# A change to a kernel

A Trainium2 kernel in Tile for eight cores. Each change is traced through the code before it is run; then its result is given, and at the end why.

## The inputs

From the reference program:

~~~python
D_MODEL = 1024
BATCH = 1
SEQ = 512
DEPTH = 1
CHUNK = 64
Q_BLOCK = 128
FOX_HEADS = 8
FOX_HEAD_DIM = 64
FOX_WIDTH = FOX_HEADS * FOX_HEAD_DIM
DIFF_HEADS = 4
DIFF_HALF_DIM = 64
DIFF_HEAD_DIM = 2 * DIFF_HALF_DIM
DIFF_WIDTH = DIFF_HEADS * DIFF_HEAD_DIM
MIX_WIDTH = FOX_WIDTH + DIFF_WIDTH
IN_COLS = 3 * FOX_WIDTH + FOX_HEADS + 3 * DIFF_WIDTH
PEER_HEADS = 8
PEER_N_KEYS = 128
PEER_N_EXPERTS = PEER_N_KEYS * PEER_N_KEYS
PEER_HALF_DIM = 128
PEER_QUERY_DIM = 2 * PEER_HALF_DIM
PEER_TOPK = 16
PEER_TOKEN_BLOCK = 128
RMS_EPS = 1e-6
kernel_name = "hybrid_fox_diffattn_peer_block"
_drawn_inputs = setup_float32
def setup_float32(seed: int = 0) -> dict:
    key = jax.random.key(0)
    ks = jax.random.split(key, 17)
    f32 = jnp.float32
    n = lambda k, shape, sc: jax.random.normal(k, shape, f32) * sc
    return {
        "x": n(ks[0], (BATCH, SEQ, D_MODEL), 1.0),
        "norm1_g": 1.0 + n(ks[1], (DEPTH, D_MODEL), 0.02),
        "w_in": n(ks[2], (DEPTH, D_MODEL, IN_COLS), D_MODEL ** -0.5),
        "b_f": 2.5 + n(ks[3], (DEPTH, FOX_HEADS), 0.5),
        "lambda_q1": n(ks[4], (DEPTH, DIFF_HALF_DIM), 0.1),
        "lambda_k1": n(ks[5], (DEPTH, DIFF_HALF_DIM), 0.1),
        "lambda_q2": n(ks[6], (DEPTH, DIFF_HALF_DIM), 0.1),
        "lambda_k2": n(ks[7], (DEPTH, DIFF_HALF_DIM), 0.1),
        "subln_g": 1.0 + n(ks[8], (DEPTH, DIFF_HEAD_DIM), 0.02),
        "w_out": n(ks[9], (DEPTH, MIX_WIDTH, D_MODEL), MIX_WIDTH ** -0.5),
        "norm2_g": 1.0 + n(ks[10], (DEPTH, D_MODEL), 0.02),
        "peer_w_q": n(ks[11], (DEPTH, D_MODEL, PEER_HEADS * PEER_QUERY_DIM), D_MODEL ** -0.5),
        "peer_sub_keys": n(ks[12], (DEPTH, PEER_HEADS, 2, PEER_N_KEYS, PEER_HALF_DIM), PEER_HALF_DIM ** -0.5),
        "peer_u": n(ks[13], (DEPTH, PEER_N_EXPERTS, D_MODEL), D_MODEL ** -0.5),
        "peer_v": n(ks[14], (DEPTH, PEER_N_EXPERTS, D_MODEL), 0.5),
        "final_g": 1.0 + n(ks[15], (D_MODEL,), 0.02),
    }
def setup_float32(seed=0):
    import zlib
    import numpy as np
    out = dict(_drawn_inputs(seed))
    spreads = {}
    factors = {}
    for name, (base, spread) in spreads.items():
        noise = np.random.default_rng([zlib.crc32(name.encode()), seed]).standard_normal(out[name].shape)
        drawn = base * np.exp(spread * noise) if base else spread * noise
        out[name] = __import__('jax').numpy.asarray(drawn.astype(out[name].dtype))
    for name, factor in factors.items():
        out[name] = (out[name] * factor).astype(out[name].dtype)
    return out
def setup_inputs():
    return {k: jnp.asarray(v).astype(jnp.bfloat16) for k, v in setup_float32(0).items()}
~~~

## The kernel

This version passes the check below. Parts that the changes do not touch are left out, as marked.

~~~python
from concourse import mybir
import concourse.bass as bass
import ml_dtypes
import numpy as np
ALU = mybir.AluOpType
AF = mybir.ActivationFunctionType
BF = mybir.dt.bfloat16
F32 = mybir.dt.float32
U32 = mybir.dt.uint32
EPS = 1e-6
BIG = 3e38
NEG = -1e30
ALL = [list(range(8))]
RECTS = ((0, 1, 16), (1, 2, 8), (2, 4, 5), (4, 8, 3), (8, 16, 1))
NCAND = sum((b - a) * n for a, b, n in RECTS)
def input_shard_spec():
    s = ("core_a", "core_b", "hbm")
    return {
        "b_f": (None, s),
        "w_out": (None, None, s),
        "norm2_g": (None, s),
        "peer_w_q": (None, None, s),
        "peer_sub_keys": (None, s, None, None, None),
        "peer_u": (None, s, None),
        "peer_v": (None, s, None),
    }
def _consts():
    bf = ml_dtypes.bfloat16
    t = np.arange(128)
    tri = np.where(t[None, :] >= t[:, None], -8.0, 0.0).astype(np.float32)
    neg = np.where(np.arange(128)[None, :] > np.arange(128)[:, None], NEG, 0.0).astype(bf)
    u = np.arange(128) % 16
    s = np.arange(128) // 16
    sel = np.zeros((128, 8, 128), np.float32)
    for k in range(8):
        for p in range(128):
            sel[p, k, 16 * k + p % 16] = 1.0
    exp8 = (s[None, :] == np.arange(8)[:, None]).astype(bf)
    dbias = np.zeros((8, 128, 768), np.float16)
    for r in range(8):
        head, par = r // 2, r % 2
        slope = 2.0 ** (-2 * (head + 1))
        for tile, off, n in ((par, 0, 256), (3 - par, 256, 512)):
            q = tile * 128 + np.arange(128)[:, None]
            k = np.arange(n)[None, :]
            b = -8.0 * slope * np.abs(q - k)
            dbias[r, :, off:off + n] = np.where(k // 64 <= q // 64, b, -60000.0)
    m2 = (u[:, None] == u[None, :]).astype(np.float32) / 1024.0
    cb = np.zeros((128, 384), bf)
    cb[:, 0:128] = np.eye(128)
    cb[:, 128:256] = neg
    cb[0:8, 256:384] = exp8
    return dict(cb=cb, tri=tri, m2=m2, sel=sel.astype(bf), dbias=dbias)
def kernel(tc, ins, outs):
    with tc.manual_schedule():
        _kernel(tc, ins, outs)
def _kernel(tc, ins, outs):
    nc = tc.nc
    V, S, T, P = nc.vector, nc.scalar, nc.tensor, nc.gpsimd
    dram = {k: nc.inline_tensor(v, name="c_" + k) for k, v in _consts().items()}
    X = mybir.AxisListType.X
    def exchange(dst, src, pat, rearrange=False, **kw):
        with tc.collective(replica_groups=ALL, shared_outs=[dst], sems=1) as cc:
            kw["rearrange" if rearrange else "repeat"] = pat
            inc = cc.remote_dma_broadcast_einops(dst, src, remote_sem=cc.sems[0], **kw)
            cc.wait_inc(cc.sems[0], inc, acquire=[dst])
    AG = "R p f -> S p R f"
    with tc.sbuf_pool(name="sb", bufs=1) as sb, tc.psum_pool(name="ps", bufs=1) as ps:
        cnt = [0]
        def bank(tag="a", bufs=4, shape=(128, 512), dt=F32):
            cnt[0] += 1
            return ps.tile(list(shape), dt, name=f"ps{cnt[0]}", tag=tag, bufs=bufs)
# ... lines 73 to 88 stand in the diff
        rows = sb.tile([10, 128], BF, name="rows")
        S.dma_start(rows[0:8, :], ins["norm1_g"][0].rearrange("(k p) -> k p", p=128))
        P.dma_start(rows[8:9, :], ins["norm2_g"][0:1, :])
        P.dma_start(rows[9:10, :], ins["subln_g"][0:1, :])
        lamr = sb.tile([1, 4, 64], BF, name="lamr")
        for i, k in enumerate(("lambda_q1", "lambda_k1", "lambda_q2", "lambda_k2")):
            P.dma_start(lamr[:, i, :], ins[k][0:1, :])
        bfr = sb.tile([1, 1], BF, name="bfr")
        P.dma_start(bfr[:], ins["b_f"][0:1, :])
        fg8 = sb.tile([8, 128], BF, name="fg8")
        P.dma_start(fg8[:], ins["final_g"].rearrange("(k p) -> k p", p=128))
        W = sb.tile([128, 8, 577], BF, name="W", tag="w9", bufs=2)
        w = ins["w_in"][0]
        for o, src, n in ((0, pid * 64, 64), (64, pid * 64 + 512, 64), (384, pid * 64 + 1024, 64),
                          (448, (pid // 2) * 128 + 2568, 128), (576, pid + 1536, 1),
                          (256, (pid // 2) * 128 + 2056, 128), (128, (pid // 2) * 128 + 1544, 128)):
            nc.sync.dma_start(W[:, :, o:o + n], w[:, bass.ds(src, n)].rearrange("(k p) c -> p k c", p=128))
        tri = sb.tile([128, 128], F32, name="tri")
        nc.sync.dma_start(tri[:], dram["tri"][:, :])
        dbias = sb.tile([128, 768], mybir.dt.float16, name="dbias", tag="eqb", bufs=2)
        nc.sync.dma_start(dbias[:], dram["dbias"][bass.ds(pid, 1)].rearrange("a p f -> (a p) f"))
        dmask = sb.tile([128, 768], F32, name="dmask", tag="eq", bufs=2)
# ... lines 111 to 128 stand in the diff
        Vt = [sb.tile([128, 4, 1024], BF, name=f"Vt{r}", tag="uv", bufs=5) for r in range(4)]
        def load_v(r):
            if r == 0:
                V.memset(Vt[0][:, :, 0:1], 0.0)
            for j in range(4):
                i = r * 4 + j
                nc.sync.dma_start(Vt[r][:, j, :], ins["peer_v"][0][i * 128:(i + 1) * 128, :])
# ... lines 136 to 143 stand in the diff
        V.memset(epst[:], EPS)
        pv = V.partition_id()
        iotj = sb.tile([128, 128, 16], BF, name="iotj")
        P.iota(iotj[:], [[1, 128], [0, 16]], base=0, channel_multiplier=0, allow_small_or_imprecise_dtypes=True)
        iotc = sb.tile([128, NCAND, 16], BF, name="iotc")
        P.iota(iotc[:], [[1, NCAND], [0, 16]], base=0, channel_multiplier=0, allow_small_or_imprecise_dtypes=True)
        pt = bank("s", 2)
# ... lines 151 to 162 stand in the diff
        sq = big("sq")
# ... lines 164 to 170 stand in the diff
            for k in range(8):
                T.matmul(rbp[:, sl], lhsT=ones[:], rhs=sq[:, k, sl], start=(k == 0), stop=(k == 7))
        for k in range(8):
            if k % 3 == 2:
# ... lines 175 to 194 stand in the diff
        for i in range(2):
            V.tensor_tensor(lj[:, i, :], lamr[:, 2 * i, :], lamr[:, 2 * i + 1, :], ALU.mult)
        V.tensor_reduce(l2[:], lj[:], X, ALU.add)
        S.activation(l2[:], l2[:], AF.Exp)
        V.scalar_tensor_tensor(lv[:, 0:1], l2[:, 0:1], 0.8 - 0.6, l2[:, 1:2], ALU.add, ALU.subtract)
# ... lines 200 to 220 stand in the diff
        S.activation(az[:], az[:], AF.Ln, bias=1.0)
        lf = sb.tile([128, 7], F32, name="lf")
        V.scalar_tensor_tensor(lf[:, 0:4], zf[:], 0.0, az[:], ALU.min, ALU.subtract)
        V.tensor_scalar(lf[:, 4:5], lf[:, 0:1], -8.0, None, ALU.mult)
        for i in (1, 2):
            V.scalar_tensor_tensor(lf[:, 4 + i:5 + i], lf[:, i:i + 1], -8.0, lf[:, 3 + i:4 + i], ALU.mult, ALU.add)
# ... lines 227 to 291 stand in the diff
            V.tensor_tensor(s2[:, 3:4], s2[:, 2:3], lam, ALU.mult)
# ... lines 293 to 391 stand in the diff
            d = st_[qq]
            sc = scs[qq // 2][:, qq % 2]
            m = sb.tile([128, 2, 16], F32, name=f"m{qq}", tag="m", bufs=2)
            ix = sb.tile([128, 2, 16], U32, name=f"ix{qq}", tag="ix", bufs=2)
            tmp = sb.tile([128, 2, 128], F32, name=f"tm{qq}", tag="tm", bufs=2)
            for p in range(2):
                V.max(m[:, p, 0:8], sc[:, p, :])
            for p in range(2):
                V.match_replace(tmp[:, p, :], m[:, p, 0:8], sc[:, p, :], -BIG)
            for p in range(2):
                V.max_index(ix[:, p, 0:8], m[:, p, 0:8], sc[:, p, :])
            for p in range(2):
                V.max(m[:, p, 8:16], tmp[:, p, :])
            for p in range(2):
                V.max_index(ix[:, p, 8:16], m[:, p, 8:16], tmp[:, p, :])
            ca = small("ca", NCAND, bufs=2)
            ce = small("ce", NCAND, bufs=2)
            cd = sb.tile([128, 2, 16], F32, name=f"cd{qq}", tag="cd", bufs=2)
            def rects(eng, dst, src):
                o = 0
                for a, b, n in RECTS:
                    eng.tensor_tensor(dst[:, o:o + (b - a) * n].rearrange("p (a n) -> p a n", n=n),
                                      src[:, 0, a:b].unsqueeze(2).to_broadcast([128, b - a, n]),
                                      src[:, 1, 0:n].unsqueeze(1).to_broadcast([128, b - a, n]), ALU.add)
                    o += (b - a) * n
            rects(V, ca, m)
            V.tensor_scalar(cd[:, 0, :], ix[:, 0, :], 128.0, None, ALU.mult)
            V.tensor_copy(cd[:, 1, :], ix[:, 1, :])
            rects(P, ce, cd)
            tv = small("tv", 16, bufs=2)
            ti = small("ti", 16, U32, 2)
            ca2 = small("ca2", NCAND, bufs=2)
            V.max(tv[:, 0:8], ca[:])
            V.match_replace(ca2[:], tv[:, 0:8], ca[:], -BIG)
            V.max_index(ti[:, 0:8], tv[:, 0:8], ca[:])
            V.max(tv[:, 8:16], ca2[:])
            dd = sb.tile([128, 4, 16], F32, name=f"d{qq}", tag="d", bufs=2)
            V.max_index(ti[:, 8:16], tv[:, 8:16], ca2[:])
            V.tensor_scalar(dd[:, 0, :], tv[:], tv[:, 0:1], None, ALU.subtract)
            S.activation(dd[:, 1, :], dd[:, 0, :], AF.Tanh, scale=rc2[:, qq:qq + 1])
            tf = small("tf", 16, BF, 2)
            V.tensor_copy(tf[:], ti[:])
            eq = sb.tile([128, NCAND, 16], BF, name=f"eq{qq}", tag="eqb", bufs=2)
            V.tensor_tensor(eq[:], iotc[:], tf[:].unsqueeze(1).to_broadcast([128, NCAND, 16]), ALU.is_equal)
            ep = sb.tile([128, NCAND, 16], F32, name=f"ep{qq}", tag="eq", bufs=2)
            P.tensor_tensor(ep[:], eq[:], ce[:].unsqueeze(2).to_broadcast([128, NCAND, 16]), ALU.mult)
            z = small("z", 2, bufs=2)
            pk = sb.tile([128, 3, 16], BF, name=f"pk{qq}", tag="pk", bufs=2)
            V.tensor_scalar(dd[:, 2, :], dd[:, 1, :], -1.0, 1.0, ALU.mult, ALU.add)
            V.reciprocal(dd[:, 2, :], dd[:, 2, :])
            V.scalar_tensor_tensor(dd[:, 3, :], dd[:, 1, :], 1.0, dd[:, 2, :], ALU.add, ALU.mult, accum_out=z[:, 0:1])
            V.reciprocal(z[:, 1:2], z[:, 0:1])
            V.tensor_scalar(pk[:, 2, :], dd[:, 3, :], z[:, 1:2], None, ALU.mult)
            d.update(ep=ep, pk=pk)
        def route_b(qq):
            ep, pk = st_[qq]["ep"], st_[qq]["pk"]
            code = small("co", 16, U32, 2)
            with nc.allow_low_precision(reason="one nonzero integer below 2**14 per row"):
                V.tensor_reduce(code[:], ep[:].rearrange("p c k -> p k c"), X, ALU.add)
            ij = sb.tile([128, 2, 16], U32, name=f"ij{qq}", tag="ij", bufs=2)
            V.tensor_scalar(ij[:, 0, :], code[:], 7, None, ALU.logical_shift_right)
            V.tensor_scalar(ij[:, 1, :], code[:], 127, None, ALU.bitwise_and)
            V.tensor_copy(pk[:, 0:2, :], ij[:])
        def send_routes(qq):
            tp = bank("g", 2, (128, 4, 128), BF)
            T.transpose(tp[0:48, 0, :], st_[qq]["pk"][:].rearrange("p a b -> p (a b)"), ident)
            pkT = sb.tile([48, 128], BF, name=f"pkT{qq}", tag="pkT", bufs=2)
            S.activation(pkT[:], tp[0:48, 0, :], AF.Copy)
            own = sb.tile([128, 3, 16], BF, name=f"own{qq}", tag="own", bufs=2)
            exchange(own[:].rearrange("p a b -> p (a b)"), pkT[:], "R (w k) (S u) -> S (R k) (w u)", True, sizes=dict(u=16, k=16))
            st_[qq]["own"] = own
        def onehots(qq):
            own = st_[qq]["own"]
            def bc(i):
                return own[:, i, :].unsqueeze(1).to_broadcast([128, 128, 16])
            AB = sb.tile([128, 2, 128, 16], BF, name=f"AB{qq}", tag="w9", bufs=2)
            A, B = AB[:, 0], AB[:, 1]
            V.tensor_tensor(A, iotj[:], bc(0), ALU.is_equal)
            V.tensor_tensor(B, iotj[:], bc(1), ALU.is_equal)
            V.tensor_tensor(A, A, bc(2), ALU.mult)
            st_[qq]["AB"] = (A, B)
        def gates(qq, cs):
            A, B = st_[qq]["AB"]
            if 0 in cs:
                st_[qq]["Gs"] = sb.tile([128, 128, 16], BF, name=f"Gs{qq}", tag="Gs", bufs=2)
            Gs = st_[qq]["Gs"]
            for c in cs:
                gp = bank("g", 2, (128, 4, 128))
                for u in range(4):
                    T.matmul(gp[:, u, :], lhsT=B[:, :, c * 4 + u], rhs=A[:, :, c * 4 + u], start=True, stop=True)
                S.activation(Gs[:, :, c * 4:(c + 1) * 4], gp[:].rearrange("p u i -> p i u"), AF.Copy)
            if 3 in cs:
                Gr = sb.tile([128, 8, 256], BF, name=f"Gr{qq}", tag="Gr", bufs=4)
                exchange(Gr[:], Gs[:].rearrange("p (c i) u -> p c (i u)", c=8), "R p S f -> S p R f", True)
                st_[qq]["Gr"] = Gr
        hid = [big("hid0"), big("hid1")]
        def hidden(i):
            hh = bank()
            for k in range(8):
                T.matmul(hh[:], lhsT=UT[i // 4][:, k, (i % 4) * 128:(i % 4 + 1) * 128], rhs=hnT[:, k, :], start=(k == 0), stop=(k == 7))
            S.activation(hid[i // 8][:, i % 8, :], hh[:], AF.Gelu)
        def gate_hidden(qq, z):
            gv = st_[qq]["Gr"][:].rearrange("p R (i u) -> p i R u", u=16)
            hv = hid[z][:, :, qq * 128:(qq + 1) * 128].rearrange("p i (R u) -> p i R u", R=8)
            V.tensor_tensor(hv, hv, gv[:, z * 8:(z + 1) * 8], ALU.mult)
        def residual():
            htp = bank()
            for qq in range(4):
                T.transpose(htp[:, qq * 128:(qq + 1) * 128], hs[:, qq * 128:(qq + 1) * 128], identf[:])
            hts = f2("hts")
            S.activation(hts[:], htp[:], AF.Copy)
            hown = sb.tile([128, 4, 128], F32, name="hown")
            exchange(hown[:].rearrange("p a b -> p (a b)"), hts[:], "R (S u) f -> S (R u) f", True, sizes=dict(u=16))
            return hown
        def outputs(qq, half):
            sl = slice(qq * 128, (qq + 1) * 128)
            hl = slice(half * 512, (half + 1) * 512)
            if half == 0:
                st_[qq]["os"] = f2("os", (128, 1024), BF)
                st_[qq]["rv"] = f2("rv", (128, 1024), BF)
            osb, rv = st_[qq]["os"], st_[qq]["rv"]
            ov = bank()
            for i in range(16):
                T.matmul(ov[:], lhsT=hid[i // 8][:, i % 8, sl], rhs=Vt[i // 4][:, i % 4, hl], start=(i == 0), stop=(i == 15))
            S.activation(osb[:, hl], ov[:], AF.Copy)
            if qq == 3:
                exchange(rv[:, hl], osb[:, hl], "R (S u) d -> S (R u) d", True, sizes=dict(u=16))
            elif half == 1:
                exchange(rv[:], osb[:], "R (S u) d -> S (R u) d", True, sizes=dict(u=16))
        def finish_a(qq):
            rv = st_[qq]["rv"]
            pr = bank("s", 2)
            for s in range(8):
                T.matmul(pr[:, 0:128], lhsT=sel[:, s, :], rhs=rv[:, s * 128:(s + 1) * 128], start=(s == 0), stop=(s == 7))
            h2 = small("h2", 128, bufs=2)
            V.tensor_tensor(h2[:], pr[:, 0:128], hown[:, qq, :], ALU.add)
            s2 = small("s2", 2, bufs=2)
            jk = small("jk", 128, bufs=2)
            S.activation(jk[:], h2[:], AF.Square, accum_out=s2[:, 0:1])
            st_[qq].update(h2=h2, s2=s2)
        def finish_b(qq):
            sl = slice(qq * 128, (qq + 1) * 128)
            h2, s2 = st_[qq]["h2"], st_[qq]["s2"]
            pm = bank("s", 2)
            T.matmul(pm[:, 0:1], lhsT=m2[:], rhs=s2[:, 0:1], start=True, stop=True)
            rstd_of(s2[:, 1:2], pm[:, 0:1], 1.0)
            y = small("y", 128, BF, 2)
            V.scalar_tensor_tensor(y[:], h2[:], s2[:, 1:2], fgs[:], ALU.mult, ALU.mult)
            yg = f2("yg", (128, 1024), BF)
            exchange(yg[:], y[:], "R (s u) d -> S (R u) (s d)", sizes=dict(u=16))
            nc.sync.dma_start(outs[0][0][sl, :], yg[:])
        scores(0)
        scores(1)
        fgp = bank("g", 2)
        T.matmul(fgp[:, 0:128], lhsT=exp8, rhs=fg8[:], start=True, stop=True)
        fgs = sb.tile([128, 128], F32, name="fgs")
        S.activation(fgs[:], fgp[:, 0:128], AF.Copy)
# ... lines 549 to 580 left out
        S.preload_act_table_set("natural_log_exp_and_others")
# ... lines 582 to 611 left out
~~~

## The check

Each version is built for the chip and then run in the instruction-level simulator with its race detector on. The run must end, and the outputs must be finite and agree with the reference within bounds. A version can fail by a data race, a semaphore race, a deadlock, NaN or inf, wrong values, a read of memory that it has not written, or a refusal by the build. The simulator fills memory that was never written with NaN and refuses most reads of bytes that still belong to an earlier tile. Tile gives a tile its slot at its first write; tiles of one tag take their slots in the order in which the code first writes them, while other ready work may be reordered; a deadlock over slots is found when the kernel is built.

## Change 1, to the kernel above

~~~diff
--- before.py
+++ after.py
@@ -73,16 +73,25 @@
         def f2(name, shape=(128, 512), dt=F32):
             cnt[0] += 1
             return sb.tile(list(shape), dt, name=f"{name}_{cnt[0]}", tag="f2", bufs=8)
-        def big(name):
-            return sb.tile([128, 8, 512], BF, name=name, tag="t8", bufs=4)
+        def big(name, shape=(128, 8, 512)):
+            return sb.tile(list(shape), BF, name=name, tag="t8", bufs=4)
         def small(name, n, dt=F32, bufs=4):
             cnt[0] += 1
             return sb.tile([128, n], dt, name=f"{name}_{cnt[0]}", tag=name, bufs=bufs)
-        S.preload_act_table_set("natural_log_exp_and_others")
         xT = big("xT")
         for tt in range(2):
-            nc.sync.dma_start(xT[:, :, tt * 256:(tt + 1) * 256], ins["x"][0][tt * 256:(tt + 1) * 256, :], transpose=True)
+            S.dma_start(xT[:, :, tt * 256:(tt + 1) * 256], ins["x"][0][tt * 256:(tt + 1) * 256, :], transpose=True)
+        S.preload_act_table_set("natural_log_exp_and_others")
         pid = nc.sync.partition_id()
+        warm = sb.tile([128, 512], BF, name="warm")
+        V.memset(warm[:], 0.0)
+        ones = sb.tile([128, 128], BF, name="ones")
+        V.memset(ones[:], 1.0)
+        junk = bank("g", 2)
+        def keep_warm(n):
+            for _ in range(n):
+                T.matmul(junk[:], lhsT=ones[:], rhs=warm[:], start=True, stop=True)
+        keep_warm(10)
         cb = sb.tile([128, 384], BF, name="cb")
         S.dma_start(cb[:], dram["cb"][:, :])
         ident, neg, exp8 = cb[:, 0:128], cb[:, 128:256], cb[0:8, 256:384]
@@ -111,18 +120,20 @@
         def widen_bias():
             P.tensor_scalar(dmask[:], dbias[:], -50000.0, NEG, ALU.is_le, ALU.mult)
             P.tensor_tensor(dmask[:], dmask[:], dbias[:], ALU.add)
-        wof = sb.tile([64, 8, 128], BF, name="wof")
-        nc.sync.dma_start(wof[:], ins["w_out"][0][0:512, :].rearrange("(h p) c -> p h c", p=64))
-        wod = sb.tile([128, 4, 128], BF, name="wod")
-        nc.sync.dma_start(wod[:], ins["w_out"][0][512:1024, :].rearrange("(h p) c -> p h c", p=128))
+        wof = sb.tile([128, 8, 128], BF, name="wof")
+        for t in range(2):
+            nc.sync.dma_start(wof[t * 64:(t + 1) * 64], ins["w_out"][0][0:512, :].rearrange("(h p) c -> p h c", p=64))
         skT = sb.tile([128, 256], BF, name="skT")
         nc.sync.dma_start(skT[:], ins["peer_sub_keys"][0, 0].rearrange("a k c -> (a k) c"), transpose=True)
         UT = [sb.tile([128, 8, 512], BF, name=f"UT{r}", tag="uv", bufs=5) for r in range(4)]
         for r in range(4):
             nc.sync.dma_start(UT[r][:], ins["peer_u"][0][r * 512:(r + 1) * 512, :], transpose=True)
         wq = sb.tile([128, 8, 256], BF, name="wq")
+        wod = sb.tile([128, 4, 128], BF, name="wod")
         def load_wq():
+            V.memset(wod[:, :, 0:1], 0.0)
             V.memset(wq[:, :, 0:1], 0.0)
+            nc.sync.dma_start(wod[:], ins["w_out"][0][512:1024, :].rearrange("(h p) c -> p h c", p=128))
             nc.sync.dma_start(wq[:], ins["peer_w_q"][0].rearrange("(k p) c -> p k c", p=128))
         sel = sb.tile([128, 8, 128], BF, name="sel")
         m2 = sb.tile([128, 128], F32, name="m2")
@@ -136,8 +147,6 @@
             if r == 0:
                 nc.sync.dma_start(sel[:], dram["sel"][:, :, :])
                 nc.sync.dma_start(m2[:], dram["m2"][:, :])
-        ones = sb.tile([128, 128], BF, name="ones")
-        V.memset(ones[:], 1.0)
         onef = sb.tile([128, 128], F32, name="onef")
         V.memset(onef[:], 1.0)
         epst = sb.tile([128, 1], F32, name="epst")
@@ -151,12 +160,6 @@
         T.matmul(pt[:, 0:10], lhsT=rows[:], rhs=ident[0:10, 0:10], start=True, stop=True)
         gcol = sb.tile([128, 10], F32, name="gcol")
         V.tensor_copy(gcol[:], pt[:, 0:10])
-        junk = bank("g", 2)
-        def keep_warm(n):
-            for _ in range(n):
-                T.matmul(junk[:], lhsT=ones[:], rhs=warm[:], start=True, stop=True)
-        warm = sb.tile([128, 512], BF, name="warm")
-        V.memset(warm[:], 0.0)
         def rstd_of(out, src, scale):
             S.activation(out, src, AF.Ln, bias=epst[0:out.shape[0], :], scale=scale)
             S.activation(out, out, AF.Exp, scale=-0.5)
@@ -164,7 +167,6 @@
         rbp = bank("s", 2)
         rb = f2("rb")
         xg = big("xg")
-        keep_warm(10)
         for tt in range(2):
             sl = slice(tt * 256, (tt + 1) * 256)
             V.tensor_tensor(sq[:, :, sl], xT[:, :, sl], xT[:, :, sl], ALU.mult)
@@ -175,20 +177,6 @@
                 S.activation(xg[:, k, :], xT[:, k, :], AF.Copy, scale=gcol[:, k:k + 1])
             else:
                 V.tensor_scalar(xg[:, k, :], xT[:, k, :], gcol[:, k:k + 1], None, ALU.mult)
-        rstd_of(rb[:], rbp[:], 1.0 / 1024)
-        identf = sb.tile([128, 128], F32, name="identf")
-        pqk = bank()
-        for k in range(8):
-            T.matmul(pqk[:], lhsT=W[:, k, 0:128], rhs=xg[:, k, :], start=(k == 0), stop=(k == 7))
-        rcp = bank("g", 2)
-        for tt in range(4):
-            T.matmul(rcp[:, tt:tt + 1], lhsT=rb[0:1, tt * 128:(tt + 1) * 128], rhs=onef[0:1, 0:1], start=True, stop=True)
-        rc = sb.tile([128, 4], F32, name="rc")
-        V.tensor_copy(rc[:], rcp[:, 0:4])
-        qT = sb.tile([64, 512], BF, name="qT")
-        kT = sb.tile([64, 512], BF, name="kT")
-        V.tensor_tensor(qT[:], pqk[0:64, :], rb[0:64, :], ALU.mult)
-        V.tensor_tensor(kT[:], pqk[64:128, :], rb[64:128, :], ALU.mult)
         lv = sb.tile([1, 2], F32, name="lv")
         lj = sb.tile([1, 2, 64], F32, name="lj")
         l2 = sb.tile([1, 2], F32, name="l2")
@@ -200,21 +188,35 @@
         V.tensor_copy(lv[:, 1:2], bfr[:])
         sgcol = sb.tile([128, 1], F32, name="sgcol")
         V.tensor_scalar(sgcol[:], gcol[:, 9:10], 1.0 - 0.2, None, ALU.mult)
-        vv = sb.tile([128, 4, 256], BF, name="vv")
-        V.memset(vv[:, :, 192:256], 1.0)
-        zf = sb.tile([128, 4], F32, name="zf")
+        rstd_of(rb[:], rbp[:], 1.0 / 1024)
+        identf = sb.tile([128, 128], F32, name="identf")
+        pqk = bank()
+        for k in range(8):
+            T.matmul(pqk[:], lhsT=W[:, k, 0:128], rhs=xg[:, k, :], start=(k == 0), stop=(k == 7))
+        rcp = bank("g", 2)
         lvp = bank("g", 2)
+        T.matmul(lvp[:, 0:2], lhsT=onef[0:1, :], rhs=lv[:], start=True, stop=True)
+        for tt in range(4):
+            T.matmul(rcp[:, tt:tt + 1], lhsT=rb[0:1, tt * 128:(tt + 1) * 128], rhs=onef[0:1, 0:1], start=True, stop=True)
+        rc = sb.tile([128, 4], F32, name="rc")
+        V.tensor_copy(rc[:], rcp[:, 0:4])
         lvb = sb.tile([128, 2], F32, name="lvb")
         lam, bfc = lvb[:, 0:1], lvb[:, 1:2]
+        V.tensor_copy(lvb[:], lvp[:, 0:2])
+        qT = sb.tile([64, 512], BF, name="qT")
+        kT = sb.tile([64, 512], BF, name="kT")
+        V.tensor_tensor(qT[:], pqk[0:64, :], rb[0:64, :], ALU.mult)
+        V.tensor_tensor(kT[:], pqk[64:128, :], rb[64:128, :], ALU.mult)
+        vv = sb.tile([128, 4, 256], BF, name="vv")
+        V.memset(vv[:, :, 64:128], 1.0)
+        zf = sb.tile([128, 4], F32, name="zf")
         for tt in range(4):
             pvf = bank()
             for k in range(8):
                 T.matmul(pvf[:, 0:193], lhsT=xg[:, k, tt * 128:(tt + 1) * 128], rhs=W[:, k, 384:577], start=(k == 0), stop=(k == 7))
-            if tt == 0:
-                T.matmul(lvp[:, 0:2], lhsT=onef[0:1, :], rhs=lv[:], start=True, stop=True)
-                V.tensor_copy(lvb[:], lvp[:, 0:2])
             V.tensor_scalar(zf[:, tt:tt + 1], pvf[:, 192:193], rc[:, tt:tt + 1], bfc, ALU.mult, ALU.add)
-            S.activation(vv[:, tt, 0:192], pvf[:, 0:192], AF.Copy, scale=rc[:, tt:tt + 1])
+            S.activation(vv[:, tt, 0:64], pvf[:, 0:64], AF.Copy, scale=rc[:, tt:tt + 1])
+            S.activation(vv[:, tt, 128:256], pvf[:, 64:192], AF.Copy, scale=rc[:, tt:tt + 1])
         az = sb.tile([128, 4], F32, name="az")
         V.scalar_tensor_tensor(az[:], zf[:], -1.0, zf[:], ALU.mult, ALU.max)
         S.activation(az[:], az[:], AF.Exp, scale=-1.0)
@@ -227,65 +229,51 @@
         pdk = bank()
         for k in range(8):
             T.matmul(pdk[:], lhsT=W[:, k, 256:384], rhs=xg[:, k, :], start=(k == 0), stop=(k == 7))
-        pdq = bank()
-        for k in range(8):
-            T.matmul(pdq[:], lhsT=W[:, k, 128:256], rhs=xg[:, k, :], start=(k == 0), stop=(k == 7))
         cp = bank("s", 2)
         for tt in range(4):
             sl = slice(tt * 128, (tt + 1) * 128)
             T.matmul(cp[:, sl], lhsT=lf[:, tt:tt + 1].to_broadcast([128, 128]), rhs=tri[:], start=True, stop=(tt == 0))
             if tt:
                 T.matmul(cp[:, sl], lhsT=lf[:, 3 + tt:4 + tt].to_broadcast([128, 128]), rhs=onef[:], start=False, stop=True)
+        gate = f2("gate")
+        V.tensor_copy(gate[:, 0:256], cp[:, 0:256])
+        V.tensor_copy(gate[:, 256:512], cp[:, 256:512])
         kd = sb.tile([128, 512], BF, name="kd")
-        qd = sb.tile([128, 2, 128], BF, name="qd")
-        sl0 = (pv % 2) * 128
-        sl1 = 384 - (pv % 2) * 128
-        gate = f2("gate")
         V.tensor_tensor(kd[:], pdk[:], rb[:], ALU.mult)
-        V.tensor_tensor(qd[:, 0, :], pdq[:, bass.ds(sl0, 128)], rb[:, bass.ds(sl0, 128)], ALU.mult)
-        V.tensor_tensor(qd[:, 1, :], pdq[:, bass.ds(sl1, 128)], rb[:, bass.ds(sl1, 128)], ALU.mult)
-        V.tensor_copy(gate[:], cp[:])
-        def softmax_exp(sp, bias, n, name):
-            e = f2("e" + name)
-            st = small("st", 4, bufs=8)
-            V.tensor_tensor_reduce(out=e[:, 0:n], in0=sp, in1=bias, scale=-0.125, scalar=BIG, op0=ALU.add, op1=ALU.min,
-                                   accum_out=st[:, 0:1])
-            S.activation(e[:, 0:n], e[:, 0:n], AF.Exp, scale=-1.0, bias=st[:, 0:1], accum_out=st[:, 1:2])
-            return e, st
         widen_bias()
         pT = sb.tile([128, 4, 512], BF, name="pT", tag="Gs", bufs=2)
-        fes = []
-        sps = []
-        for tt in range(4):
+        fsp, fes, dsp, dfs = {}, {}, {}, {}
+        def fox_scores(tt):
             n = (tt + 1) * 128
-            sp = bank()
+            fsp[tt] = sp = bank()
             T.matmul(sp[:, 0:n], lhsT=qT[:, tt * 128:n], rhs=kT[:, 0:n], start=True, stop=False, skip_group_check=True)
             T.matmul(sp[:, tt * 128:n], lhsT=ident, rhs=neg, start=False, stop=True, skip_group_check=True)
-            sps.append(sp)
-        dsp = {}
-        for s_, n, tag in ((1, 512, "s"), (0, 256, "g")):
+        def diff_scores(s_, n, tag):
             for c in range(2):
-                dsp[s_, c] = bank(tag, 2)
+                dsp[s_, c] = bank(tag, 4 if tag == "a" else 2)
                 T.matmul(dsp[s_, c][:, 0:n], lhsT=qd[c * 64:(c + 1) * 64, s_, :], rhs=kd[c * 64:(c + 1) * 64, 0:n], start=True, stop=True)
-        for tt in range(4):
+        def fox_exp(tt):
             n = (tt + 1) * 128
             e = f2(f"ef{tt}")
             st = small("st", 4, bufs=8)
-            V.tensor_tensor_reduce(out=e[:, 0:n], in0=sps[tt][:, 0:n], in1=gate[:, 0:n], scale=-0.125, scalar=BIG, op0=ALU.add, op1=ALU.min,
+            V.tensor_tensor_reduce(out=e[:, 0:n], in0=fsp[tt][:, 0:n], in1=gate[:, 0:n], scale=-0.125, scalar=BIG, op0=ALU.add, op1=ALU.min,
                                    accum_out=st[:, 0:1])
-            pb = small("pb", 512, BF, 4)
+            fes[tt] = pb = small("pb", 512, BF, 4)
             S.activation(pb[:, 0:n], e[:, 0:n], AF.Exp, scale=-1.0, bias=st[:, 0:1])
-            fes.append(pb)
-        dfs = {}
-        for s_, n, off in ((1, 512, 256), (0, 256, 0)):
+        def diff_exp(s_, n, off):
             for c in range(2):
-                dfs[s_, c] = softmax_exp(dsp[s_, c][:, 0:n], dmask[:, off:off + n], n, f"d{s_}{c}")
+                e = f2(f"ed{s_}{c}")
+                st = small("st", 4, bufs=8)
+                V.tensor_tensor_reduce(out=e[:, 0:n], in0=dsp[s_, c][:, 0:n], in1=dmask[:, off:off + n], scale=-0.125, scalar=BIG,
+                                       op0=ALU.add, op1=ALU.min, accum_out=st[:, 0:1])
+                S.activation(e[:, 0:n], e[:, 0:n], AF.Exp, scale=-1.0, bias=st[:, 0:1], accum_out=st[:, 1:2])
+                dfs[s_, c] = e, st
         def fox_transpose(tt):
             tp = bank("a", 4, (128, 4, 128), BF)
             for kb in range(tt + 1):
                 T.transpose(tp[:, kb, :], fes[tt][:, kb * 128:(kb + 1) * 128], ident)
             V.tensor_copy(pT[:, 0:tt + 1, tt * 128:(tt + 1) * 128], tp[:, 0:tt + 1, :])
-        def diff_combine(s, n):
+        def diff_weights(s, n):
             (e1, s1), (e2, s2) = dfs[s, 0], dfs[s, 1]
             V.reciprocal(s1[:, 2:3], s1[:, 1:2])
             V.reciprocal(s2[:, 2:3], s2[:, 1:2])
@@ -293,99 +281,137 @@
             V.tensor_scalar(e2[:, 0:n], e2[:, 0:n], s2[:, 3:4], None, ALU.mult)
             pb = small("pb", 512, BF, 4)
             V.scalar_tensor_tensor(pb[:, 0:n], e1[:, 0:n], s1[:, 2:3], e2[:, 0:n], ALU.mult, ALU.subtract)
+            return pb
+        exs = [sb.tile([128, 256], BF, name=f"exs{h}") for h in range(2)]
+        exg = [sb.tile([128, 8, 256], BF, name=f"exg{h}", tag="Gr", bufs=4) for h in range(2)]
+        def fox_out(h):
+            op = bank()
+            last = 2 * h + 1
+            for kb in range(last + 1):
+                lo = max(kb, 2 * h) * 128
+                T.matmul(op[:, lo - h * 256:256], lhsT=vv[:, kb, 0:128], rhs=pT[:, kb, lo:h * 256 + 256], start=(kb == 0),
+                         stop=(kb == last), skip_group_check=True)
+            oz = f2("oz")
+            S.activation(oz[0:64, 0:256], op[64:128, 0:256], AF.Ln)
+            S.activation(oz[0:64, 0:256], oz[0:64, 0:256], AF.Exp, scale=-1.0)
+            for t in range(2):
+                V.tensor_tensor(exs[h][t * 64:(t + 1) * 64, 0:128], op[0:64, t * 128:(t + 1) * 128], oz[0:64, t * 128:(t + 1) * 128], ALU.mult)
+        def diff_out(s, n, pb):
             nb = n // 128
             tp = bank("g", 2, (128, 4, 128), BF)
             for kb in range(nb):
                 T.transpose(tp[:, kb, :], pb[:, kb * 128:(kb + 1) * 128], ident)
             pd = sb.tile([128, 4, 128], BF, name=f"pd{s}", tag="pd", bufs=2)
             S.activation(pd[:, 0:nb, :], tp[:, 0:nb, :], AF.Copy)
+            od = bank()
             for kb in range(nb):
-                T.matmul(od[:, s * 128:(s + 1) * 128], lhsT=vv[:, kb, 64:192], rhs=pd[:, kb, :], start=(kb == 0), stop=(kb == nb - 1))
-        for tt in range(4):
-            fox_transpose(tt)
-        op, oz = bank(), bank()
-        for kb in range(4):
-            T.matmul(op[0:64, kb * 128:512], lhsT=vv[:, kb, 0:64], rhs=pT[:, kb, kb * 128:512], start=(kb == 0), stop=(kb == 3),
-                     skip_group_check=True)
-            T.matmul(oz[0:64, kb * 128:512], lhsT=vv[:, kb, 192:256], rhs=pT[:, kb, kb * 128:512], start=(kb == 0), stop=(kb == 3),
-                     skip_group_check=True)
-        oa = sb.tile([64, 512], BF, name="oa")
-        ozs = f2("ozs")
-        V.reciprocal(ozs[0:64, :], oz[0:64, :])
-        V.tensor_tensor(oa[:], op[0:64, :], ozs[0:64, :], ALU.mult)
-        fg = big("foxg")
-        exchange(fg[0:64], oa[:], AG)
+                T.matmul(od[:, 0:128], lhsT=vv[:, kb, 128:256], rhs=pd[:, kb, :], start=(kb == 0), stop=(kb == nb - 1))
+            ods = sb.tile([128, 128], BF, name=f"ods{s}")
+            S.activation(ods[:], od[:, 0:128], AF.Square)
+            ssp = bank("g", 2)
+            T.matmul(ssp[:, 0:128], lhsT=ones[:], rhs=ods[:], start=True, stop=True)
+            rsd = sb.tile([128, 128], F32, name=f"rsd{s}")
+            rstd_of(rsd[:], ssp[:, 0:128], 1.0 / 128)
+            V.scalar_tensor_tensor(exs[s][:, 128:256], od[:, 0:128], sgcol[:, 0:1], rsd[:], ALU.mult, ALU.mult)
+        hs = f2("hs")
+        hgx = [sb.tile([128, 260], BF, name=f"hgx{h}") for h in range(2)]
+        hgT = big("hgT", (128, 2, 8, 260))
+        hnT = big("hnT")
+        rs2 = sb.tile([128, 4], F32, name="rs2")
+        rc2 = sb.tile([128, 4], F32, name="rc2")
+        qhi = sb.tile([128, 2, 2, 256], BF, name="qhi")
+        qlo = sb.tile([128, 2, 2, 256], BF, name="qlo")
+        def project(h):
+            hl = slice(h * 256, (h + 1) * 256)
+            hp = bank()
+            for r in range(8):
+                for t in range(2):
+                    T.matmul(hp[:, t * 128:(t + 1) * 128], lhsT=wof[t * 64:(t + 1) * 64, r, :], rhs=exg[h][t * 64:(t + 1) * 64, r, 0:128],
+                             start=(r == 0), stop=False, skip_group_check=True)
+            for r in range(8):
+                t = r % 2 if h == 0 else 1 - r % 2
+                T.matmul(hp[:, t * 128:(t + 1) * 128], lhsT=wod[:, r // 2, :], rhs=exg[h][:, r, 128:256],
+                         start=False, stop=(r >= 6), skip_group_check=True)
+            V.tensor_tensor(hs[:, hl], hp[:, 0:256], xT[:, bass.ds(pv, 1), hl].rearrange("p a f -> p (a f)"), ALU.add)
+            V.tensor_scalar(hgx[h][:, 0:256], hs[:, hl], gcol[:, 8:9], None, ALU.mult)
+            hsq = sb.tile([128, 256], BF, name=f"hsq{h}")
+            S.activation(hsq[:], hs[:, hl], AF.Square)
+            sp2 = bank("g", 2)
+            for t in range(2):
+                T.matmul(sp2[:, t:t + 1], lhsT=hsq[:, t * 128:(t + 1) * 128], rhs=ones[:, 0:1], start=True, stop=True)
+            V.tensor_copy(hgx[h][:, 256:260].bitcast(F32), sp2[:, 0:2])
+            exchange(hgT[:, h], hgx[h][:], AG)
+        def renorm(h):
+            hl = slice(h * 256, (h + 1) * 256)
+            cl = slice(2 * h, 2 * h + 2)
+            V.tensor_reduce(rs2[:, cl], hgT[:, h, :, 256:260].bitcast(F32).rearrange("p r c -> p c r"), X, ALU.add)
+            rstd_of(rs2[:, cl], rs2[:, cl], 1.0 / 1024)
+            rbp2 = bank("g", 2)
+            dgs = f2("dgs", (128, 2, 128))
+            for t in range(2):
+                V.tensor_scalar(dgs[:, t, :], identf[:], rs2[:, 2 * h + t:2 * h + t + 1], None, ALU.mult)
+                T.matmul(rbp2[:, t * 128:(t + 1) * 128], lhsT=onef[:], rhs=dgs[:, t, :], start=True, stop=True)
+            hn = sb.tile([128, 256], BF, name=f"hn{h}")
+            V.scalar_tensor_tensor(hn[:], hs[:, hl], gcol[:, 8:9], rbp2[:, 0:256], ALU.mult, ALU.mult)
+            V.tensor_scalar(rc2[:, cl], rs2[:, cl], 0.5, None, ALU.mult)
+            exchange(hnT[:, :, hl], hn[:], AG)
+        def queries(h):
+            qp = bank("a", 4, (128, 2, 256))
+            for p in range(2):
+                for k in range(8):
+                    T.matmul(qp[:, p, :], lhsT=wq[:, k, p * 128:(p + 1) * 128], rhs=hgT[:, h, k, 0:256], start=(k == 0), stop=(k == 7))
+            S.activation(qhi[:, h], qp[:], AF.Copy)
+            V.tensor_tensor(qlo[:, h], qp[:], qhi[:, h], ALU.subtract)
+        fox_scores(0)
+        fox_scores(1)
+        fox_exp(0)
+        fox_exp(1)
+        pdq = bank("s", 2)
+        for k in range(8):
+            T.matmul(pdq[:], lhsT=W[:, k, 128:256], rhs=xg[:, k, :], start=(k == 0), stop=(k == 7))
+        qd = sb.tile([128, 2, 128], BF, name="qd")
+        sl0 = (pv % 2) * 128
+        sl1 = 384 - (pv % 2) * 128
+        V.tensor_tensor(qd[:, 0, :], pdq[:, bass.ds(sl0, 128)], rb[:, bass.ds(sl0, 128)], ALU.mult)
+        V.tensor_tensor(qd[:, 1, :], pdq[:, bass.ds(sl1, 128)], rb[:, bass.ds(sl1, 128)], ALU.mult)
+        diff_scores(0, 256, "g")
+        diff_exp(0, 256, 0)
+        fox_scores(2)
+        fox_scores(3)
+        fox_transpose(0)
+        fox_transpose(1)
+        fox_exp(2)
+        fox_exp(3)
+        fox_out(0)
+        w0 = diff_weights(0, 256)
+        diff_scores(1, 512, "s")
+        diff_exp(1, 512, 256)
+        diff_out(0, 256, w0)
+        exchange(exg[0][:], exs[0][:], AG)
         load_wq()
-        od = bank("s", 2)
-        diff_combine(1, 512)
-        diff_combine(0, 256)
-        ods = sb.tile([128, 256], BF, name="ods")
-        S.activation(ods[:], od[:, 0:256], AF.Square)
-        ssp = bank()
-        T.matmul(ssp[:, 0:256], lhsT=ones[:], rhs=ods[:], start=True, stop=True)
-        rsd = f2("rsd", (128, 256))
-        rstd_of(rsd[:], ssp[:, 0:256], 1.0 / 128)
-        ob = sb.tile([128, 256], BF, name="ob")
-        V.scalar_tensor_tensor(ob[:], od[:, 0:256], sgcol[:, 0:1], rsd[:], ALU.mult, ALU.mult)
-        dg = sb.tile([128, 8, 256], BF, name="dg", tag="Gr", bufs=4)
-        exchange(dg[:], ob[:], AG)
+        fox_transpose(2)
+        fox_transpose(3)
+        w1 = diff_weights(1, 512)
+        fox_out(1)
+        diff_out(1, 512, w1)
+        exchange(exg[1][:], exs[1][:], AG)
         V.tensor_copy(identf[:], ident)
-        hp = bank()
-        for r in range(8):
-            T.matmul(hp[:], lhsT=wof[:, r, :], rhs=fg[0:64, r, :], start=(r == 0), stop=False, skip_group_check=True)
-        for r in range(8):
-            for s in range(2):
-                tile = r % 2 if s == 0 else 3 - r % 2
-                T.matmul(hp[:, tile * 128:(tile + 1) * 128], lhsT=wod[:, r // 2, :], rhs=dg[:, r, s * 128:(s + 1) * 128],
-                         start=False, stop=(r == 7), skip_group_check=True)
-        hs = f2("hs")
-        V.tensor_tensor(hs[:], hp[:], xT[:, bass.ds(pv, 1), :].rearrange("p a f -> p (a f)"), ALU.add)
-        hg = sb.tile([128, 512], BF, name="hg")
-        V.tensor_scalar(hg[:], hs[:], gcol[:, 8:9], None, ALU.mult)
-        hsq = sb.tile([128, 512], BF, name="hsq")
-        S.activation(hsq[:], hs[:], AF.Square)
-        hgT = big("hgT")
-        sp2 = bank("s", 2)
-        T.matmul(sp2[0:1, :], lhsT=ones[:, 0:1], rhs=hsq[:], start=True, stop=True)
-        ssr = f2("ssr", (1, 512))
-        S.activation(ssr[:], sp2[0:1, :], AF.Copy)
-        ssg = f2("ssg", (8, 512))
-        exchange(hgT[:], hg[:], AG)
-        exchange(ssg[:], ssr[:], "R p f -> S (R p) f")
-        qhi = sb.tile([128, 2, 512], BF, name="qhi")
-        qlo = sb.tile([128, 2, 512], BF, name="qlo")
-        qps = []
-        for p in range(2):
-            qp = bank()
-            qps.append(qp)
-            for k in range(8):
-                T.matmul(qp[:], lhsT=wq[:, k, p * 128:(p + 1) * 128], rhs=hgT[:, k, :], start=(k == 0), stop=(k == 7))
-            if p == 0:
-                sp3 = bank("s", 2)
-                T.matmul(sp3[:], lhsT=onef[0:8, :], rhs=ssg[:], start=True, stop=True)
-                rb2 = f2("rb2")
-                rstd_of(rb2[:], sp3[:], 1.0 / 1024)
-                hn = sb.tile([128, 512], BF, name="hn")
-                V.scalar_tensor_tensor(hn[:], hs[:], gcol[:, 8:9], rb2[:], ALU.mult, ALU.mult)
-                hnT = big("hnT")
-                exchange(hnT[:], hn[:], AG)
-            S.activation(qhi[:, p, :], qp[:], AF.Copy)
-            V.tensor_tensor(qlo[:, p, :], qp[:], qhi[:, p, :], ALU.subtract)
-        rc2p = bank("g", 2)
-        for tt in range(4):
-            T.matmul(rc2p[:, tt:tt + 1], lhsT=rb2[0:1, tt * 128:(tt + 1) * 128], rhs=onef[0:1, 0:1], start=True, stop=True)
-        rc2 = sb.tile([128, 4], F32, name="rc2")
-        V.tensor_scalar(rc2[:], rc2p[:, 0:4], 0.5, None, ALU.mult)
+        project(0)
+        project(1)
+        queries(0)
+        renorm(0)
+        queries(1)
+        renorm(1)
         load_v(0)
         scs = []
         def scores(pair):
             sc = bank("s", 2, (128, 2, 2, 128))
             scs.append(sc)
             for h in range(2):
-                sl = slice((pair * 2 + h) * 128, (pair * 2 + h + 1) * 128)
+                sl = slice(h * 128, (h + 1) * 128)
                 for p in range(2):
-                    T.matmul(sc[:, h, p, :], lhsT=qhi[:, p, sl], rhs=skT[:, p * 128:(p + 1) * 128], start=True, stop=False)
-                    T.matmul(sc[:, h, p, :], lhsT=qlo[:, p, sl], rhs=skT[:, p * 128:(p + 1) * 128], start=False, stop=True)
+                    T.matmul(sc[:, h, p, :], lhsT=qhi[:, pair, p, sl], rhs=skT[:, p * 128:(p + 1) * 128], start=True, stop=False)
+                    T.matmul(sc[:, h, p, :], lhsT=qlo[:, pair, p, sl], rhs=skT[:, p * 128:(p + 1) * 128], start=False, stop=True)
         S.preload_act_table_set("gelu_and_others")
         st_ = [dict() for _ in range(4)]
         def route_a(qq):
~~~

### Trace

1. Hunks in order.
 - Hunk 1: `big` takes a shape (tag "t8", 4 bufs); the xT transposes move to `S.dma_start`; `warm`, `ones`, `junk` ("g") and `keep_warm(10)` move up.
 - Hunk 2: `wof` becomes [128,8,128] with two copies; the `wod` load moves into `load_wq`.
 - Hunks 3–5: the old places of `ones`, `junk`, `warm` and `keep_warm(10)` go.
 - Hunks 6–7: the lam/bias block precedes `rstd_of(rb...)`; `lvp` is written before `rcp`; `vv` columns become fox 0:64, ones 64:128, diff 128:256.
 - Hunk 8: `pdq` moves later; scores and exps become functions.
 - Hunk 9: attention output, projection, norm and queries are split in halves: `exs`, `exg` ("Gr"), `hgx`, `hgT` [128,2,8,260], `rs2`, `rc2`, `qhi`/`qlo` [128,2,2,256]; `scores` indexes by pair.

2. Warm-up. `V.memset(warm[:], 0.0)` and `V.memset(ones[:], 1.0)` stand before `keep_warm(10)`, which reads both. Each matmul has start=True and N=512, one full bank. The reads are of written bytes.

3. Transposes on two queues: xT is issued from ACT, `skT` and `UT` from SP. Could they be in flight together and corrupt each other? Tile serializes transposing DMAs of different descriptor streams, which is the wait that the Trainium skill's DMA page asks for. Closed by that.

4. Tag "g": first writes run junk, lvp, rcp, then dsp[0,0], dsp[0,1], the diff tp, ssp. With 2 bufs lvp takes the second slot, and rcp waits for junk's ten matmuls. dsp[0,0] and dsp[0,1] wait for `V.tensor_copy(rc...)` and `V.tensor_copy(lvb...)`, both earlier in the code. The diff tp waits for `diff_exp(0, 256, 0)`, also earlier. No cycle.

5. Tag "a", 4 slots: pqk, pvf0–3, pdk, fsp0, fsp1, fsp2, fsp3, tp0, tp1. fsp2 and fsp3 need pvf slots and pdk's, whose readers come earlier. tp0 and tp1 need fsp0 and fsp1, read by `fox_exp(0)` and `fox_exp(1)`, earlier on V. The following op needs tp0, freed by V's copy in `fox_transpose(0)`. Order holds.

6. Tag "s": cp is freed by the two `gate` copies. dsp[1,0] and dsp[1,1] follow pdq and cp, and pdq is freed by the two `qd` products, earlier. Tag "f2", 8 slots: rb, gate, ef0, ef1, ed00, ed01, ef2, ef3; the ninth, oz, takes ef0, whose Exp is earlier. ed10 and ed11 can take ef1 and another freed tile, since `diff_weights(0, 256)`, the last reader of ed00 and ed01, precedes them. Tag "pb", 4 slots: w0 takes pb0, freed by `fox_transpose(0)`. Nothing circular.

7. Tag "t8": xT, sq, xg, hgT fill 4 slots. hnT is fifth, first written in `renorm(0)`, after both `project` calls read xT, and sq is already dead. Growth is 4 × 128 B = 512 B, too small to sum.

8. `fox_out`. h=0, last=1: kb=0 has lo=0, op[:,0:256], pT[:,0,0:256]; kb=1 has lo=128, op[:,128:256], pT[:,1,128:256]. h=1, last=3: kb=0 to 2 give op[:,0:256] from pT 256:512; kb=3 has lo=384, op[:,128:256]. Only kb=0 starts, over all 256 columns, so the bits are cleared once. Rows 64–127 hold the row sums from the ones columns. `oz` is Ln then Exp(-1), and `exs` gets tile t on partitions 64t. `diff_out` fills columns 128:256, so all of `exs` is written before its exchange.

9. `project(h)`, fox loop. hp is one bank, [128,512] F32. For each r, t=0 then t=1: `start=(r == 0)` on `hp[:, t * 128:(t + 1) * 128]`. Does the second start disturb the first group?
 - r=0, t=0: start, columns 0:128 written, their bits set.
 - r=0, t=1: start again. By the Trainium skill's PSUM page a first_mm matmul clears the bits of the whole 2 KiB bank on each quadrant written, not only its columns. M=128, so all four quadrants are cleared. Columns 128:256 are written and set; bits of 0:128 are now clear, data kept.
 - r=1, t=0: start=False, bits clear, so it overwrites. The product of r=0 for columns 0:128 is lost.
 - r=1, t=1: bits set, adds.
 - r=7 and the `wod` loop add normally; no later start occurs.
 So columns 0:128 lack fox head 0, for h=0 (tile 0) and h=1 (tile 2). `skip_group_check=True` waives the group check and changes no bit.

10. Test of step 9 against other groups. `scores`, `cp` and `rbp` start a region and finish its accumulation before the next start in the bank. The removed projection had a single start over all 512 columns. Only `project` interleaves two open groups in a bank.

11. Same loop, other hazard: t=0 uses array rows 0–63 and t=1 rows 64–127, different row tiles writing one bank and the same quadrants. Queue order does not separate row tiles; the PSUM page says such writes can collide. In `diff_scores` the two halves go to separate banks, here they do not. Whether the check's race detector models overlap of two TensorE matmuls is not shown, so this is possible rather than certain.

12. Size of the loss. At token 0 the fox output of one head is its v row, spread about 1; over 64 rows of `w_out` with spread 1/32 it contributes about 8/32 = 0.25 against x of spread 1. Later tokens average more and lose less. The lost term enters `hs`, then `hgx`, the queries and the top-16 choice, where a changed order exchanges whole experts with `peer_v` spread 0.5. The values stay finite.

13. Rest of hunk 9. The wod loop: h=0 gives t = r%2; h=1 gives 1 - r%2, which is global tile 3 - r%2: matches. stop at r>=6 reaches both t. `hgx[h][:, 256:260].bitcast(F32)` starts at byte 512 and holds two fp32 sums per token; the reduce over r gives the sum over cores. `identf` is copied before `renorm`. `qhi[:, pair, p, sl]` agrees with `qhi[:, h]` of shape (p, 256). `load_wq` runs before `project` reads `wod`. These close.

14. Weighing. The lost head in step 9 follows on every schedule and gives finite wrong numbers. The row-tile conflict of step 11 would be met at the same lines but depends on the detector. The forecast is wrong values, with the bank conflict second.

Verdict before the run: it gives wrong values (chance of passing: 17 in 100).

### Result

The version failed with a data race.

~~~text
concourse.bass_interp.WorkerRaceCondition: Worker process crashed during simulation: 1 (exit code 1), 2 (exit code 1), 3 (exit code 1), 4 (exit code 1), 5 (exit code 1), 6 (exit code 1), 7 (exit code 1), 8 (exit code 1)
Worker 1 raised bass_rust.PsumBankConflict: PSUM bank conflict (core 0): PE WRITE(ps61_518) and the earlier PE WRITE(ps61_518) both use PSUM bank 4, partitions 0-31, and nothing orders them: the earlier instruction is PE instruction #264 and engine PE is only synchronized with PE instructions through #260. PSUM collision: two Tensor Engine matmuls from different row tiles (stationary operands at SBUF partitions 0 and 64, tiling mode 64x128) write the same PSUM bank quadrant (partitions 0-127 and 0-127) without ordering. The PE array runs different row tiles of one tiling mode concurrently; on  [cut]
Prior Instruction I-519 :  PE Matmult wait:S[DMAHOSTGEN1_88]>=16 out=[dt.float32@ps61_518_set:[[512, 128], [1, 128]]] in=[dt.bfloat16@exg0_341_set:[[2048, 64], [1, 128]], dt.bfloat16@wof_151_set:[[1024, 64], [1, 128]]] start_tensor_calc=True stop_tensor_calc=False tile_size=(64, 128) tile_position=(0, 0) ldweights=False  layer=timed_kernel
Current Instruction I-520 :  PE Matmult out=[dt.float32@ps61_518_set+128:[[512, 128], [1, 128]]] in=[dt.bfloat16@exg0_341_set+131072:[[2048, 64], [1, 128]], dt.bfloat16@wof_151_set+65536:[[1024, 64], [1, 128]]] start_tensor_calc=True stop_tensor_calc=False tile_size=(64, 128) tile_position=(64, 0) ldweights=False  layer=timed_kernel
Prior Instruction Traceback:
File "kernel.py", line 56, in kernel
_kernel(tc, ins, outs)
File "kernel.py", line 399, in _kernel
project(0)
File "kernel.py", line 329, in project
T.matmul(hp[:, t * 128:(t + 1) * 128], lhsT=wof[t * 64:(t + 1) * 64, r, :], rhs=exg[h][t * 64:(t + 1) * 64, 
~~~

## Trying a fix

Step 11 found this fault: the message's I-519 and I-520, at stationary partitions 0 and 64, write `ps61_518`, `project(0)`'s `hp`, in bank 4; PE #264 is unordered, synchronized only through #260. Step 9's second start needs cure too; one bank per `t` supplies both.

~~~diff
--- before.py
+++ after.py
@@ -324,14 +324,16 @@
         def project(h):
             hl = slice(h * 256, (h + 1) * 256)
-            hp = bank()
+            hp = [bank(), bank()]
             for r in range(8):
                 for t in range(2):
-                    T.matmul(hp[:, t * 128:(t + 1) * 128], lhsT=wof[t * 64:(t + 1) * 64, r, :], rhs=exg[h][t * 64:(t + 1) * 64, r, 0:128],
+                    T.matmul(hp[t][:, 0:128], lhsT=wof[t * 64:(t + 1) * 64, r, :], rhs=exg[h][t * 64:(t + 1) * 64, r, 0:128],
                              start=(r == 0), stop=False, skip_group_check=True)
             for r in range(8):
                 t = r % 2 if h == 0 else 1 - r % 2
-                T.matmul(hp[:, t * 128:(t + 1) * 128], lhsT=wod[:, r // 2, :], rhs=exg[h][:, r, 128:256],
+                T.matmul(hp[t][:, 0:128], lhsT=wod[:, r // 2, :], rhs=exg[h][:, r, 128:256],
                          start=False, stop=(r >= 6), skip_group_check=True)
-            V.tensor_tensor(hs[:, hl], hp[:, 0:256], xT[:, bass.ds(pv, 1), hl].rearrange("p a f -> p (a f)"), ALU.add)
+            for t in range(2):
+                tl = slice(h * 256 + t * 128, h * 256 + (t + 1) * 128)
+                V.tensor_tensor(hs[:, tl], hp[t][:, 0:128], xT[:, bass.ds(pv, 1), tl].rearrange("p a f -> p (a f)"), ALU.add)
             V.tensor_scalar(hgx[h][:, 0:256], hs[:, hl], gcol[:, 8:9], None, ALU.mult)
             hsq = sb.tile([128, 256], BF, name=f"hsq{h}")
~~~

Each bank now receives one row tile and one start, so the collision and the lost head 0 both go. Tag "a" keeps its four slots; the two extra tiles per `project` reuse slots whose readers stand earlier. The later `wod` matmuls use all 128 rows after a 64-row tile, as `fox_scores` already does from row tile 0. Remaining risks are that mode change from row tile 64 and a hidden fault in the later exchanges, neither of which looks likely. Chance of passing: 77 in 100.

The patched version produced NaN or inf.

~~~text
concourse.bass_interp.WorkerFailure: Worker process crashed during simulation: 3 (exit code 1), 6 (exit code 1)
Worker 3 raised bass_rust.NonfiniteError: hgx0_344 has 2 nan elements, 0.006009615384615385%
(The other workers' errors are in this exception's `raised`, and on stderr.)
~~~

### A second try, on top of the first

The run shows the first fault gone and another that it hid: the bank conflict no longer appears, and worker 3 reports 2 NaN elements in `hgx0_344`. `hgx[0]` is a BF tile of 128 × 260 = 33280 elements, and 2 / 33280 is the printed 0.00601%. Its columns 256 to 259 get fp32 sums through `V.tensor_copy(hgx[h][:, 256:260].bitcast(F32), sp2[:, 0:2])`. Taken as bf16, an fp32 word's low half is arbitrary bits, and an exponent field of all ones reads as NaN or inf. A NaN in `hs` would likely spoil more than two elements, since the products mix columns. The change's bitcast set this off. A repair can send ordinary bf16 numbers at near-fp32 accuracy: a rounded part and its remainder fit the same four columns, and `renorm` must then add them. These are the only printed bitcasts.

~~~diff
--- before.py
+++ after.py
@@ -342,10 +342,13 @@
             for t in range(2):
                 T.matmul(sp2[:, t:t + 1], lhsT=hsq[:, t * 128:(t + 1) * 128], rhs=ones[:, 0:1], start=True, stop=True)
-            V.tensor_copy(hgx[h][:, 256:260].bitcast(F32), sp2[:, 0:2])
+            V.tensor_copy(hgx[h][:, 256:258], sp2[:, 0:2])
+            V.tensor_tensor(hgx[h][:, 258:260], sp2[:, 0:2], hgx[h][:, 256:258], ALU.subtract)
             exchange(hgT[:, h], hgx[h][:], AG)
         def renorm(h):
             hl = slice(h * 256, (h + 1) * 256)
             cl = slice(2 * h, 2 * h + 2)
-            V.tensor_reduce(rs2[:, cl], hgT[:, h, :, 256:260].bitcast(F32).rearrange("p r c -> p c r"), X, ALU.add)
+            rs4 = small("rs4", 4, bufs=1)
+            V.tensor_reduce(rs4[:], hgT[:, h, :, 256:260].rearrange("p r c -> p c r"), X, ALU.add)
+            V.tensor_tensor(rs2[:, cl], rs4[:, 0:2], rs4[:, 2:4], ALU.add)
             rstd_of(rs2[:, cl], rs2[:, cl], 1.0 / 1024)
             rbp2 = bank("g", 2)
~~~

Every element of `hgx` becomes a finite bf16 number, and high plus remainder keeps about 16 bits of each sum, ample for the norm. The message width of 260 columns stays. `rs4` adds one small slot; its reuse in `renorm(1)` follows its last reader. `qlo` already uses the same subtract pattern. What remains is a further fault behind this one, in the half exchanges or in the reference bounds, since no run has yet gone past this point. Chance of passing: 80 in 100.

The patched version passed the check.

The pass bears out both repairs taken together, though no run tested the second alone and the patched version was not run on a chip. Separate banks cure the collision and step 9's loss; bf16 parts give up exact fp32 sums. For "the two extra tiles per `project`", it is one extra. For "the products mix columns", they mix partitions: a NaN at one token of `exg` would reach all 128 rows of `hp`.

## Why change 1 failed

The deciding rule for the first fault is in the message and on the Trainium skill's PSUM page: different row tiles may not access one bank at the same time, and software must separate them. Before the change every `wof` operand held 64 partitions from partition 0, so the `wof` matmuls all ran in one row tile, and the loop had a single start, at r=0, over all 512 columns. A chip would be harmed: that page measures error 1004 for such writes at four or more fp32 columns, and here there are 128.

The second fault has another rule: here the value check read `hgx[h]`, which the exchange sends without a bitcast, as bf16, so fp32 words stored in a bf16 tile and sent as bf16 are judged as pairs of bf16 numbers. Before the change the sums travelled in `ssr`, an F32 tile with its own exchange. A plain copy on a chip moves bytes, and both ends read them as fp32, so this fault belongs to the check rather than to the arithmetic, and the second try satisfies the check without mending anything that a chip would get wrong. The high part and remainder are real bf16 values.

The trace in hindsight. Step 14 ranked wrongly. Step 11 had the real pair ("different row tiles writing one bank and the same quadrants") but called it "possible rather than certain", because the detector's model was not shown. The check announces a race detector, and the PSUM page states that row tiles need ordering. The pair also comes at r=0, before any output is compared, so it had to be ranked first.

Steps 8 and 9 are sound by the PSUM page's zero-region rule. No run reached the loss of step 9, and the patched version no longer has it, since each tile has its own bank.

Step 13 followed the bitcast columns as fp32 at both ends and closed them. It did not ask how the words in between read under the tile's own BF type, where low halves can come out as NaN; the first try's run showed that. Its "two fp32 sums per token" is also wrong: each partition of those columns holds one sum for each of two tokens.

To carry over. When a contraction is split into 64-row halves starting at partitions 0 and 64 whose matmuls have one tiling mode and write the same 32-partition quadrants, check that each row tile's matmuls write their own PSUM bank, or that something orders the writes of the two row tiles; disjoint columns of one bank then protect neither against the collision nor against a second start clearing the first group's bits. Where fp32 words ride in a bf16 tile through a bitcast, check also how their halves read as bf16.
